# A change to a kernel

A Trainium2 kernel in raw Bass. Each change is traced through the code before it is run; then its result is given, and at the end why.

## The inputs

From the reference program:

~~~python
D_MODEL = 1024
BATCH = 1
SEQ = 2048
DEPTH = 1
CHUNK = 64
CONV_CH = 512
CONV_HEADS = 8
CONV_WIDTH = 31
SSM_CH = 512
SSM_GROUP_CH = 16
SSM_GROUPS = SSM_CH // SSM_GROUP_CH
SSM_STATE = 64
D_MIX = CONV_CH + SSM_CH
D_IN = 2 * CONV_CH + SSM_CH
N_EXPERTS = 64
TOP_K = 8
N_ROUTE_GROUPS = 8
TOPK_ROUTE_GROUPS = 4
D_EXPERT = 256
ROUTED_SCALE = 2.5
MOE_BLOCK = 128
NORM_EPS = 1e-6
kernel_name = 'hymba_conformer_s5_moe_block'
_drawn_inputs = setup_inputs
def setup_inputs(seed: int = 0) -> dict:
    key = jax.random.key(seed)
    ks = iter(jax.random.split(key, 40))
    f32 = jnp.float32
    def nrm(shape, scale):
        return jax.random.normal(next(ks), shape, f32) * scale
    def gain(shape):
        return 1.0 + nrm(shape, 0.05)
    L = DEPTH
    G, P, H = SSM_GROUPS, SSM_STATE, SSM_GROUP_CH
    inp = {}
    inp['x'] = nrm((BATCH, SEQ, D_MODEL), 1.0)
    inp['c'] = nrm((BATCH, D_MODEL), 1.0)
    inp['w_ada'] = nrm((L, D_MODEL, 6 * D_MODEL), D_MODEL ** -0.5)
    inp['b_ada'] = nrm((L, 6 * D_MODEL), 0.02)
    inp['g_pre_mix'] = gain((L, D_MODEL))
    inp['g_post_mix'] = gain((L, D_MODEL))
    inp['w_in'] = nrm((L, D_MODEL, D_IN), D_MODEL ** -0.5)
    inp['conv_w'] = nrm((L, CONV_WIDTH, 1, CONV_CH), CONV_WIDTH ** -0.5)
    inp['conv_b'] = nrm((L, CONV_CH), 0.02)
    inp['conv_ln_g'] = gain((L, CONV_CH))
    inp['conv_ln_b'] = nrm((L, CONV_CH), 0.02)
    inp['ssm_a_re'] = -0.5 + nrm((L, G, P), 0.01)
    inp['ssm_a_im'] = jnp.broadcast_to(jnp.pi * jnp.arange(P, dtype=f32), (L, G, P)) + nrm((L, G, P), 0.01)
    inp['ssm_log_dt'] = jax.random.uniform(next(ks), (L, G), f32, minval=math.log(0.001), maxval=math.log(0.1))
    inp['ssm_b_re'] = nrm((L, G, P, H), (2 * H) ** -0.5)
    inp['ssm_b_im'] = nrm((L, G, P, H), (2 * H) ** -0.5)
    inp['ssm_c_re'] = nrm((L, G, H, P), (2 * P) ** -0.5)
    inp['ssm_c_im'] = nrm((L, G, H, P), (2 * P) ** -0.5)
    inp['ssm_d'] = nrm((L, SSM_CH), 1.0)
    inp['ssm_w_glu'] = nrm((L, SSM_CH, SSM_CH), SSM_CH ** -0.5)
    inp['ssm_b_glu'] = nrm((L, SSM_CH), 0.02)
    inp['g_out_conv'] = gain((L, CONV_CH))
    inp['g_out_ssm'] = gain((L, SSM_CH))
    inp['w_out'] = nrm((L, D_MIX, D_MODEL), D_MIX ** -0.5)
    inp['g_pre_ffn'] = gain((L, D_MODEL))
    inp['g_post_ffn'] = gain((L, D_MODEL))
    inp['w_router'] = nrm((L, D_MODEL, N_EXPERTS), D_MODEL ** -0.5)
    inp['b_router'] = nrm((L, N_EXPERTS), 0.01)
    inp['we_gate'] = nrm((L, N_EXPERTS, D_MODEL, D_EXPERT), D_MODEL ** -0.5)
    inp['we_up'] = nrm((L, N_EXPERTS, D_MODEL, D_EXPERT), D_MODEL ** -0.5)
    inp['we_down'] = nrm((L, N_EXPERTS, D_EXPERT, D_MODEL), D_EXPERT ** -0.5)
    inp['ws_gate'] = nrm((L, D_MODEL, D_EXPERT), D_MODEL ** -0.5)
    inp['ws_up'] = nrm((L, D_MODEL, D_EXPERT), D_MODEL ** -0.5)
    inp['ws_down'] = nrm((L, D_EXPERT, D_MODEL), D_EXPERT ** -0.5)
    return inp
def setup_inputs(seed=0):
    import zlib
    import numpy as np
    out = dict(_drawn_inputs(seed))
    spreads = {}
    factors = {'ssm_a_re': 5.791, 'ssm_b_glu': 2.85}
    for name, (base, spread) in spreads.items():
        noise = np.random.default_rng([zlib.crc32(name.encode()), seed]).standard_normal(out[name].shape)
        drawn = base * np.exp(spread * noise) if base else spread * noise
        out[name] = __import__('jax').numpy.asarray(drawn.astype(out[name].dtype))
    for name, factor in factors.items():
        out[name] = (out[name] * factor).astype(out[name].dtype)
    return out
~~~

## The kernel

This version passes the check below. Parts that the changes do not touch are left out, as marked.

~~~python
from contextlib import ExitStack
import numpy as np
import concourse.bass as bass
from concourse import mybir
ALU = mybir.AluOpType
ACT = mybir.ActivationFunctionType
AX = mybir.AxisListType
F32 = mybir.dt.float32
F32R = mybir.dt.float32r
BF16 = mybir.dt.bfloat16
I32 = mybir.dt.int32
U32 = mybir.dt.uint32
P = 128
T, D = 2048, 1024
KD = D // P
NH = 2
HT = T // NH
TPH = HT // P
NT = T // P
# ... lines 20 to 25 left out
G, HG, S = 32, 16, 64
NPR = G // 2
E, TOPK, NG, TOPG = 64, 8, 8, 4
DE = 256
FE = DE // P
BLK = 128
NB = (T * TOPK + E * (BLK - 1)) // BLK + 1
NB += NB % 2
NROW = NB + 2
NCOL = NB + 4
EPS = 1e-6
AREA = 50104
# ... lines 38 to 43 stand in the diff
        self.eng, self.sem, self.n = eng, sem, 0
    def add(self, ins):
        ins.then_inc(self.sem, 1)
# ... lines 47 to 50 left out
    def do(self, *instructions):
        for ins in instructions:
            self.add(ins)
        self.sync()
def numbered(keys):
    return {k: n for n, k in enumerate(keys)}
def build(nc, A, out):
    ctx = ExitStack()
    with ctx:
        def sb(name, shape, dt=F32):
            return ctx.enter_context(nc.sbuf_tensor(name, shape, dt))
        def sem(name):
            return ctx.enter_context(nc.semaphore(name))
        def dram(name, shape, dt=F32):
            return nc.dram_tensor(name, shape, dt).ap()
        mod_d = dram("mod_d", [6, D])
# ... lines 67 to 69 left out
        x1_d = dram("x1_d", [T, D])
        h2_d = dram("h2_d", [T + BLK, D])
        acc_d = dram("acc_d", [T + BLK, D])
        rows_d = dram("rows_d", [P * NCOL, 2])
        be_d = dram("be_d", [3 * P], I32)
        with nc.sbuf_tensor("arena", [P, AREA], F32) as arena:
            pass
        with ExitStack() as low:
            raw = low.enter_context(nc.sbuf_tensor("raw", [P, 2 * WSLOT], F32))
            whi = low.enter_context(nc.sbuf_tensor("whi", [P, 2 * WSLOT], F32R))
            wlo = low.enter_context(nc.sbuf_tensor("wlo", [P, 2 * WSLOT], F32R))
            with nc.sbuf_tensor("ws_raw", [P, WC], F32) as ws_raw:
                pass
            xhi, xlo = (low.enter_context(nc.sbuf_tensor(n, [P, D], F32R)) for n in ("xhi", "xlo"))
# ... lines 84 to 86 left out
        def cut(n):
# ... lines 88 to 90 left out
            return arena[:, a:a + n]
        big0 = cut(8192)
        us = cut(4096)
        ut = cut(4096)
# ... lines 95 to 104 left out
        UT = ut.rearrange("p (g c) -> p g c", g=G)
        GA = ut.rearrange("p (q i c) -> p q i c", q=CT, i=CH)
# ... lines 107 to 117 left out
        xb = xbr.rearrange("p (s n) -> p s n", s=3)
# ... lines 119 to 135 left out
        st = sb("st", [P, 64])
# ... lines 137 to 139 left out
        seg = bo
        segb = [ytok, ly]
        psm = ctx.enter_context(nc.psum_tensor("psm", [P, 8, 512], F32))
# ... lines 143 to 148 stand in the diff
        s_ada_in0 = sem("ada_in0")
        s_ada_in1 = sem("ada_in1")
        s_small_in = sem("small_in")
# ... lines 152 to 194 left out
        s_h2_ready = sem("h2_ready")
        s_h2_out0 = sem("h2_out0")
        s_h2_out1 = sem("h2_out1")
        s_ws_lo = sem("ws_lo")
        s_xg_in0 = sem("xg_in0")
        s_xg_in1 = sem("xg_in1")
        s_y_act = sem("y_act")
# ... lines 202 to 217 stand in the diff
        s_const_ok = sem("const_ok")
        s_nat_ready = sem("nat_ready")
        s_csig_ok = sem("csig_ok")
# ... lines 221 to 263 left out
        s_whi_ready = sem("whi_ready")
        s_rows_back = sem("rows_back")
        s_fs_ready = sem("fs_ready")
        s_dve_step = sem("dve_step")
        s_v_ready = sem("v_ready")
        s_bn_ready = sem("bn_ready")
        s_row_ready = sem("row_ready")
        s_ro_ready = sem("ro_ready")
# ... lines 272 to 285 stand in the diff
        s_ya_out = sem("ya_out")
        tpk = []
        mmk = []
# ... lines 289 to 333 left out
        wada = [us.rearrange("p (k n) -> p k n", k=KD), ut.rearrange("p (k n) -> p k n", k=KD)]
# ... lines 335 to 339 left out
        first = [(nar[:, 0:S], A["ssm_a_re"][0]), (nar[:, S:P], A["ssm_a_re"][0]),
                 (nai[:, 0:S], A["ssm_a_im"][0]), (nai[:, S:P], A["ssm_a_im"][0]),
                 (ndt[:, 0:1], A["ssm_log_dt"][0].unsqueeze(1)),
# ... lines 343 to 359 left out
        V, SC, TE, PO, SY = nc.vector, nc.scalar, nc.tensor, nc.gpsimd, nc.sync
# ... lines 361 to 364 left out
        ob = ut[:, 0:1024]
        h2b = ut[:, 1024:3072].rearrange("p (s n) -> p s n", s=2)
        junk = ut[:, 3072:4096]
# ... lines 368 to 370 left out
        def cut2(size, shape=None, dt=F32, base=tabs, **kw):
            a = cur[0]
            cur[0] += size
            r = base[:, a:a + size]
            if dt is not F32:
                r = r.bitcast(dt)
            return r.rearrange(shape, **kw) if shape else r
        wr = cut2(512, "p (k e) -> p k e", k=KD)
        scores, biased, bm, rep, pen, rbias = (cut2(64) for _ in range(6))
        v8 = cut2(64, "p (g m) -> p g m", g=NG)
        cmpa, cmpb = (cut2(64, "p (g m) -> p g m", g=NG) for _ in range(2))
        gs, rank, gm, gp, t8 = (cut2(8) for _ in range(5))
        gsum = cut2(8)
        selbf = cut2(512, "p (i e) -> p i e", dt=BF16, i=NT)
        selcum = cut2(544, "p (i e) -> p i e", dt=BF16, i=NT + 1)
# ... lines 386 to 400 stand in the diff
        cur[0] = 2816
        W = work
        rinit = cut2(2 * NCOL, "p (b w) -> p b w", base=W, w=2)
        tabl = cut2(2 * NCOL, "p (b w) -> p b w", base=W, w=2)
        pint = cut2(64, dt=I32, base=W)
        bep = cut2(3, base=W)
        bei = cut2(3, dt=I32, base=W)
        bidx = cut2(2, base=W)
        mint = cut2(1, dt=I32, base=W)
        idxg = [cut2(1, dt=U32, base=W) for _ in range(2)]
        nbi = cut2(1, dt=I32, base=W)
        nbm = cut2(1, dt=I32, base=W)
        idxs = cut2(1, dt=U32, base=W)
        assert cur[0] <= 3904, cur[0]
        bof = bo.rearrange("p a n -> p (a n)")
        berow = bof[0:1, 0:3 * P].bitcast(I32)
# ... lines 417 to 419 left out
        n_split, n_come, n_base = (ly[0:1, NROW + n * E:NROW + (n + 1) * E].bitcast(I32) for n in range(3))
        ordi, splits = (ytok[0:1, n * NROW:(n + 1) * NROW].bitcast(I32) for n in range(2))
        xg = [xbr[:, 0:1024], xbr[:, 1024:2048]]
        XH, XL = (a[:, :].rearrange("p (k t) -> p k t", k=KD) for a in (xhi, xlo))
        HH, HL = (a[:, :].rearrange("p (f t) -> p f t", f=FE) for a in (hhi, hlo))
# ... lines 425 to 430 stand in the diff
            if h == 1:
                sgk += [("ln", 0, i) for i in range(TPH)]
# ... lines 433 to 438 left out
        def _(sp):
            for dst, src in first:
                SY.dma_start(dst, src, allow_slow_non_contiguous=True).then_inc(s_par_in, 16)
            for n in range(12):
# ... lines 443 to 447 left out
                if n == 1:
                    for dst, src in small:
                        SY.dma_start(dst, src, allow_slow_non_contiguous=True).then_inc(s_small_in, 16)
                if n >= 1:
                    sp.wait_ge(s_seg_ok, n)
                    SY.dma_start(modf[(n - 1) * 512:n * 512].unsqueeze(0), seg[0:1, (n - 1) % 2, :]).then_inc([s_mod_out0, s_mod_out1][(n - 1) % 2], 16)
            sp.wait_ge(s_seg_ok, 12)
            SY.dma_start(modf[11 * 512:12 * 512].unsqueeze(0), seg[0:1, 1, :]).then_inc(s_mod_out1, 16)
# ... lines 456 to 467 left out
            SY.dma_start(xb[:, 2, :], A["g_pre_mix"][0].partition_broadcast(P)).then_inc(s_rows_in, 16)
            xin = [s_x_in0, s_x_in1, s_x_in2]
            def load_x(n):
# ... lines 471 to 475 left out
                SY.dma_start(xb[:, n % 3, :], x_t[n]).then_inc(xin[n % 3], 16)
# ... lines 477 to 545 left out
            def load_w(base, gate, up, down, number, split=None):
# ... lines 547 to 559 left out
                SY.dma_start(raw[:, bass.ds(base + WG, FE * D)].rearrange("p (k f) -> p k f", k=FE),
                             down.rearrange("(k p) f -> p k f", p=P)).then_inc(s_wdown_in, 16)
            def load_expert(n, number):
                e = sp.value_load(berow[0:1, bass.ds(n + 2 * P, 1)], min_val=0, max_val=E - 1)
                base, split = (n & 1) * WSLOT, None
                if not isinstance(n, int):
                    split, number, base = (sp.value_load(a[:, bass.ds(n, 1)], min_val=m, max_val=t)
                                           for a, m, t in ((n_split, 1, E), (n_come, 16, 16 * E), (n_base, 0, WSLOT)))
                load_w(base, A["we_gate"][0, bass.ds(e, 1)].rearrange("a k f -> (a k) f"),
                       A["we_up"][0, bass.ds(e, 1)].rearrange("a k f -> (a k) f"),
                       A["we_down"][0, bass.ds(e, 1)].rearrange("a k f -> (a k) f"), number, split)
# ... lines 571 to 574 left out
            SY.dma_start(gu[:, :, 0, :], A["ws_gate"][0, 0:D // 2].rearrange("(k p) f -> p k f", p=P)).then_inc(s_ws_in, 16)
            SY.dma_start(gu[:, :, 1, :], A["ws_up"][0, 0:D // 2].rearrange("(k p) f -> p k f", p=P)).then_inc(s_ws_in, 16)
            for w in range(2):
                sp.wait_ge([s_bo_out0, s_bo_out1][w], 16 * (len(bok) // 2))
            def load_tile(i):
# ... lines 580 to 586 left out
                SY.dma_start(xb[:, i % 2, :], x_t[i]).then_inc([s_xs_in0, s_xs_in1][i % 2], 16)
            sp.wait_ge(s_zero_ok, 1)
            SY.dma_start(h2_d[T:T + BLK, :], xb[:, 2, :]).then_inc(s_h2z_out, 16)
            SY.dma_start(acc_d[T:T + BLK, :], xb[:, 2, :]).then_inc(s_h2z_out, 16)
            load_tile(0)
            load_tile(1)
            for i in range(NT):
                sp.wait_ge(s_x1_ready, i + 1)
                SY.dma_start(x1_d[i * P:(i + 1) * P, :], xb[:, i % 2, :]).then_inc([s_x1_out0, s_x1_out1][i % 2], 16)
                sp.wait_ge(s_h2_ready, i + 1)
# ... lines 597 to 599 left out
                if i == 5:
                    sp.wait_ge(s_ws_lo, 1)
                    SY.dma_start(gu[:, :, 0, :], A["ws_gate"][0, D // 2:D].rearrange("(k p) f -> p k f", p=P)).then_inc(s_ws_in, 16)
                    SY.dma_start(gu[:, :, 1, :], A["ws_up"][0, D // 2:D].rearrange("(k p) f -> p k f", p=P)).then_inc(s_ws_in, 16)
# ... lines 604 to 610 left out
            def load_rows(b, w):
                SY.dma_start(xg[w], h2_d[bass.ds(b * BLK, BLK), :]).then_inc([s_xg_in0, s_xg_in1][w], 16)
            def store_y(b, w):
                sp.wait_ge(s_y_act, b + 1)
                SY.dma_start(acc_d[bass.ds(b * BLK, BLK), :], yb[w]).then_inc([s_y_out0, s_y_out1][w], 16)
            def step_rows(b, w):
                sp.wait_ge(s_xt_full, b + 2)
                load_rows(b + 3, 1 - w)
# ... lines 619 to 624 stand in the diff
            load_rows(3, 1)
            step_rows(1, 1)
            with sp.Fori(2, 6, 2) as b:
                step_rows(b, 0)
                step_rows(b + 1, 1)
            sp.wait_ge(s_be_back, 16)
# ... lines 631 to 638 left out
            for i in range(12, 15):
                SY.dma_start(xps[i], x1_d[i * P:(i + 1) * P, :]).then_inc(s_xp_in, 16)
            nexp = sp.value_load(mint[0:1, 0:1], min_val=TOPK, max_val=E)
            with sp.Fori(2, nexp) as n:
                load_expert(n, 0)
            nexp = sp.value_load(mint[0:1, 0:1], min_val=TOPK, max_val=E)
            for i in range(12):
                if i == 0:
                    sp.wait_ge(s_wlo_ready, nexp)
                    sp.wait_ge(s_wlow_ready, nexp)
# ... lines 649 to 668 stand in the diff
                if n >= banks:
                    pe.wait_ge(free, n - banks + 1)
                return ring[n % banks]
# ... lines 672 to 715 left out
            def to_hT(h):
                for i in range(TPH):
                    n = h * TPH + i
                    pe.wait_ge(s_xn_ready, n + 1)
                    for c in range(2):
                        b = take_tp(("hT", h, i, c))
                        for k in range(4):
                            m = TE.transpose(b[:, k * P:(k + 1) * P], xb[:, n % 3, (4 * c + k) * P:(4 * c + k + 1) * P], ident[:, :])
# ... lines 724 to 828 left out
            def turn_h2(i):
                pe.wait_ge(s_h2_ready, i + 1)
# ... lines 831 to 877 left out
            TE.matmul(psm[:, 1, DE:DE + E], oneb[:, :], selcum[:, NT, :], start=True, stop=True).then_inc(s_pos_full, 1)
# ... lines 879 to 952 left out
        def _(act):
            ch = Chain(act, s_act_step)
            act.wait_ge(s_par_in, 16 * NFIRST)
            SC.activation(csig[:, :], ccol[:, :], ACT.Sigmoid).then_inc(s_csig_ok, 1)
            ch.do(SC.activation(ndt[:, 1:2], ndt[:, 0:1], ACT.Exp))
            SC.mul(ndt[:, 2:3], ndt[:, 1:2], 8.0).then_inc(s_dt_ready, 1)
# ... lines 959 to 967 left out
            SC.copy(nden, nar).then_inc(s_nat_trig, 1)
            xin = [s_x_in0, s_x_in1, s_x_in2]
            def to_hT(h):
                def square(n):
# ... lines 972 to 976 left out
                    SC.activation(work[:, 2048:3072], xb[:, n % 3, :], ACT.Square, accum_out=st[:, n:n + 1]).then_inc(s_sq_ready, 1)
                def evac(i):
                    for c in range(2):
                        n = TPN["hT", h, i, c]
                        act.wait_ge(s_tp_full, n + 1)
                        SC.copy(hT[:, 4 * c:4 * c + 4, i * P:(i + 1) * P], tp[n % 2].rearrange("p (k t) -> p k t", k=4)).then_inc(s_tp_free, 1)
# ... lines 983 to 985 left out
                for i in range(TPH):
# ... lines 987 to 990 left out
                    SC.activation(xb[:, n % 3, :], xb[:, n % 3, :], ACT.Copy, scale=st[:, 32 + n:33 + n]).then_inc(s_xr_ready, 1)
# ... lines 992 to 994 left out
            def z_ssm(h):
                for j in range(CH):
                    n = MMN["zs", h, j]
                    act.wait_ge(s_mm_full, n + 1)
                    SC.copy(U[:, :, j, :], mm[n % 2].rearrange("p (g h) -> p g h", g=G)).then_inc(s_mm_free, 1)
            def u_transposed(h):
                for n in range(8):
                    k = TPN["UT", h, n]
                    act.wait_ge(s_tp_full, k + 1)
                    SC.copy(ut[:, n * 512:(n + 1) * 512], tp[k % 2]).then_inc(s_tp_free, 1)
            def z_conv(h):
                for q in range(CT):
                    for b in range(2):
# ... lines 1008 to 1013 left out
                        SC.copy(v[:, q, PAD + b * 512:PAD + (b + 1) * 512], mm[n % 2]).then_inc(s_mm_free, 1)
# ... lines 1015 to 1018 left out
                        SC.activation(sg[k % 2], mm[(n + 1) % 2], ACT.Sigmoid).then_inc(s_mm_free, 1)
            def outputs(h):
                for n in range(8):
# ... lines 1022 to 1024 left out
                    SC.activation(o, mm[k % 2].rearrange("p (g i h) -> p g i h", g=4, i=CH), ACT.Gelu_apprx_tanh).then_inc(s_mm_free, 1)
            def g_transposed(h):
                for q in range(CT):
                    for c in range(2):
# ... lines 1029 to 1031 left out
                        SC.copy(o, tp[n % 2].rearrange("p (i c) -> p i c", i=4)).then_inc(s_tp_free, 1)
            def glu(h):
                for b in range(2):
                    for q in range(CT):
# ... lines 1036 to 1039 left out
                        SC.activation(sg[k % 2], mm[n % 2], ACT.Sigmoid, bias=col[:, 3, q:q + 1]).then_inc(s_mm_free, 1)
            def norm_turns(h):
                for i in range(TPH + 1):
                    if i < TPH:
# ... lines 1044 to 1047 left out
                        SC.copy(ytok[:, :], tp[n % 2]).then_inc(s_tp_free, 1)
                    if i >= 1:
# ... lines 1050 to 1058 left out
                        SC.activation(sg[k % 2], ly[:, :], ACT.Sigmoid).then_inc(s_ly_full, 1)
# ... lines 1060 to 1070 left out
            def square_mix(i):
# ... lines 1072 to 1074 left out
                SC.activation(us[:, 2048:3072], us[:, (i % 2) * 1024:(i % 2 + 1) * 1024], ACT.Square).then_inc(s_sqm_ready, 1)
            square_mix(0)
            for i in range(NT + 2):
                c0 = 16 * (i % 2)
                if i < NT:
# ... lines 1080 to 1083 left out
                    SC.activation(ob, psm[:, 0:2, :].rearrange("p a n -> p (a n)"), ACT.Copy, scale=st[:, c0 + 2:c0 + 3]).then_inc(s_oa_ready, 1)
                if i + 1 < NT:
                    square_mix(i + 1)
                if i >= 2:
# ... lines 1088 to 1090 left out
                    SC.copy(us[:, 3072:4096], psm[:, 2:4, :].rearrange("p a n -> p (a n)")).then_inc(s_h2t_free, 1)
                if i < NT:
# ... lines 1093 to 1095 left out
                    SC.activation(junk, ob, ACT.Square, accum_out=st[:, c0 + 4:c0 + 5]).then_inc(s_so_ready, 1)
                if i >= 2:
# ... lines 1098 to 1100 left out
                    SC.activation(scores, psm[:, 7, 0:E], ACT.Sigmoid).then_inc(s_sc_ready, 1)
                if i in (5, 10, 15):
                    n = i // 5 - 1
                    act.wait_ge(s_ws_in, (32, 64, 80)[n])
                    SC.copy(whi[:, WSLOT + n * WC:WSLOT + (n + 1) * WC], wsr).then_inc(s_ws_hi, 1)
                if i < NT:
                    act.wait_ge(s_x1_ready, i + 1)
                    act.wait_ge(s_so_ready, i + 1)
                    SC.activation(junk, xb[:, i % 2, :], ACT.Square, accum_out=st[:, c0 + 7:c0 + 8]).then_inc(s_s1_ready, 1)
            def rows_high(b):
                act.wait_ge(s_xt_full, b + 1)
                SC.copy(xhi[:, :], psm[:, 2:4, :].rearrange("p a n -> p (a n)")).then_inc(s_xt_high, 1)
            def sig(b):
                act.wait_ge(s_gu_full, b + 1)
                SC.activation(sigb, psm[:, 0, 0:DE], ACT.Sigmoid).then_inc(s_sig_ready, 1)
            def out(b, w, stored=None, added=None):
# ... lines 1117 to 1121 left out
                SC.copy(yb[w], psm[:, 4:6, :].rearrange("p a n -> p (a n)")).then_inc(s_y_act, 1)
            def h_high(b):
                act.wait_ge(s_ht_full, b + 1)
                SC.copy(hhi[:, :], psm[:, 1, 0:DE]).then_inc(s_ht_high, 1)
# ... lines 1126 to 1133 stand in the diff
            def step(b, w):
                sig(b)
                rows_high(b + 1)
                out(b - 1, 1 - w, stored=((b - 1) >> 1) * 16)
                h_high(b)
            def routed_step(b, w, stored=None):
                f = act.value_load(splits[0:1, bass.ds(b - NT, 1)], min_val=0, max_val=1)
                o = act.value_load(ordi[0:1, bass.ds(b - NT, 1)], min_val=1, max_val=E)
                with act.If(f > 0):
                    split_high((o & 1) * WSLOT, (o + 1) * 16)
# ... lines 1144 to 1150 left out
                with act.If(f > 0):
                    split_high_down((o & 1) * WSLOT, (o + 1) * 16)
# ... lines 1153 to 1173 left out
            split_high(WSLOT, 32)
            step(NT, 0)
            split_high_down(WSLOT, 32)
            act.wait_ge(s_br_ready, 1)
            routed_step(NT + 1, 1, stored=NT * 8)
            nb = act.value_load(nbi[0:1, 0:1], min_val=TOPK, max_val=NB)
            with act.Fori(NT + 2, nb + NT, 2) as b:
                routed_step(b, 0)
# ... lines 1182 to 1193 stand in the diff
            tt, ts, stt = V.tensor_tensor, V.tensor_scalar, V.scalar_tensor_tensor
            do, add, sync = ch.do, ch.add, ch.sync
            def got(key):
# ... lines 1197 to 1203 left out
            for mul_, o in ((1.0, nr_), (float(CH), nn)):
                do(ts(nt1, nth, mul_, None, ALU.mult))
                do(ts(nt2, nt1, 1.0 / (2 * np.pi), MAGIC, ALU.mult, ALU.add))
                do(ts(nt2, nt2, MAGIC, None, ALU.subtract))
# ... lines 1208 to 1210 left out
            V.tensor_copy(nt3.rearrange("g (j h) -> g j h", j=CH),
                          nd[:, 0:HG].unsqueeze(1).to_broadcast([G, CH, HG])).then_inc(s_nat_angle, 1)
# ... lines 1213 to 1221 left out
            do(tt(nki, nt1, nt2, ALU.subtract), tt(nkr, nkr, nden, ALU.mult))
# ... lines 1223 to 1231 left out
            def powers():
                do(V.memset(L[:, 0, 0, :], 1.0), V.memset(L[:, 1, 0, :], 0.0), V.memset(last[:, :, :], 0.0))
                t = [PT[0][:, n * G:(n + 1) * G] for n in range(4)]
                for k in range(1, CH + 1):
                    do(tt(t[0], L[:, 0, k - 1], LR_, ALU.mult), tt(t[1], L[:, 1, k - 1], LI_, ALU.mult),
                       tt(t[2], L[:, 0, k - 1], LI_, ALU.mult), tt(t[3], L[:, 1, k - 1], LR_, ALU.mult))
                    do(tt(L[:, 0, k], t[0], t[1], ALU.subtract), tt(L[:, 1, k], t[2], t[3], ALU.add))
# ... lines 1239 to 1246 left out
            def inputs():
                dve.wait_ge(s_small_in, 16 * NSMALL)
                do(ts(X2[0:S], X2[0:S], -1.0, None, ALU.mult))
                kr, ki = (a.unsqueeze(2).to_broadcast([P, G, HG]) for a in (KR, KI))
# ... lines 1251 to 1253 left out
                do(tt(BB1, t[0], t[1], ALU.add), tt(BB2, t[2], t[3], ALU.subtract), V.memset(R[:, :, CH:, :], 0.0))
                do(ts(CN[:, 0, :, S:P], CN[:, 0, :, S:P], -1.0, None, ALU.mult))
                V.tensor_copy(ndt[:, 3:4], ndt[:, 0:1]).then_inc(s_c_ready, 1)
            def input_powers(ks):
                for k in ks:
                    t = [PT[2 * (k % 2)][:, 0:512].rearrange("p (g h) -> p g h", g=G), PT[2 * (k % 2) + 1][:, 0:512].rearrange("p (g h) -> p g h", g=G)]
                    do(tt(t[0], BB1, L[:, 0, k].unsqueeze(2).to_broadcast([P, G, HG]), ALU.mult),
                       tt(t[1], BB2, L[:, 1, k].unsqueeze(2).to_broadcast([P, G, HG]), ALU.mult))
# ... lines 1262 to 1322 left out
            stt(arow, arow, 1.0, xb[:, 2, :], ALU.add, ALU.mult).then_inc(s_arow_ready, 1)
# ... lines 1324 to 1396 left out
            def choose(i):
# ... lines 1398 to 1407 left out
                do(V.tensor_reduce(rank, cmpa, AX.X, ALU.add))
# ... lines 1409 to 1411 left out
                do(tt(b3(bm), b3(biased), gm.unsqueeze(2).to_broadcast([P, NG, 8]), ALU.mult))
                do(tt(b3(bm), b3(bm), gp.unsqueeze(2).to_broadcast([P, NG, 8]), ALU.add))
# ... lines 1414 to 1417 left out
                do(tt(selcum[:, i + 1, :], selcum[:, i, :], selbf[:, i, :], ALU.add), V.tensor_reduce(gsum[:, 0:1], pen, AX.X, ALU.add))
# ... lines 1419 to 1422 left out
            for i in range(NT + 2):
                c0 = 16 * (i % 2)
                if i < NT:
                    dve.wait_ge(s_ss_full, i + 1)
                    ts(st[:, c0:c0 + 2], psm[:, 6, 0:2], 1.0 / CC, EPS, ALU.mult, ALU.add).then_inc(s_ssn_ready, 1)
                    dve.wait_ge(s_ob_full, i + 1)
                    dve.wait_ge(s_oa_ready, i + 1)
                    stt(ob, psm[:, 4:6, :].rearrange("p a n -> p (a n)"), st[:, c0 + 3:c0 + 4], ob, ALU.mult, ALU.add).then_inc(s_o_ready, 1)
                    dve.wait_ge(s_ro_ready, i + 1)
                    stt(ob, ob, st[:, c0 + 6:c0 + 7], rows[:, 0], ALU.mult, ALU.mult).then_inc(s_t_ready, 1)
# ... lines 1433 to 1436 left out
                    stt(h2b[:, i % 2, :], xb[:, i % 2, :], st[:, c0 + 9:c0 + 10], rows[:, 1], ALU.mult, ALU.mult).then_inc(s_ha_ready, 1)
                if i >= 2:
                    choose(i - 2)
                if i in (6, 11, 16):
                    n = i // 5 - 1
                    dve.wait_ge(s_ws_hi, n + 1)
                    tt(wlo[:, WSLOT + n * WC:WSLOT + (n + 1) * WC], wsr, whi[:, WSLOT + n * WC:WSLOT + (n + 1) * WC], ALU.subtract).then_inc(s_ws_lo, 1)
            dve.wait_ge(s_sel_ready, NT)
            def counts():
                dve.wait_ge(s_pos_full, 1)
                do(ts(cnti, psm[:, 1, DE:DE + E], float(BLK - 1), None, ALU.add))
                do(ts(cnti, cnti, 7, None, ALU.arith_shift_right))
                do(V.tensor_copy(nbf, cnti))
                do(V.tensor_tensor_scan(pend, ones64, nbf, 0.0, ALU.mult, ALU.add))
                do(tt(basef, pend, nbf, ALU.subtract), V.tensor_copy(pint, pend))
                do(ts(nbi, pint[:, E - 1:E], 1, None, ALU.add))
                do(ts(nbi, nbi, 1, None, ALU.arith_shift_right))
                do(ts(nbi, nbi, 2.0, None, ALU.mult))
                do(ts(nbm, nbi, -1.0, None, ALU.add))
                do(ts(basef, basef, float(BLK), 1.0, ALU.mult, ALU.add))
                dve.wait_ge(s_rinit_ready, 1)
                for c in range(2):
                    do(ts(cntf, pend, bidx[:, c:c + 1], None, ALU.is_le))
                    do(V.tensor_reduce(bep[:, c:c + 1], cntf, AX.X, ALU.add))
                do(ts(cntf, nbf, 0.5, None, ALU.is_gt))
                do(V.tensor_tensor_scan(cntf, ones64, cntf, 0.0, ALU.mult, ALU.add))
                do(V.tensor_copy(mf, cntf[0:1, E - 1:E]), V.tensor_copy(mint[0:1, :], cntf[0:1, E - 1:E]),
                   ts(nbf, cntf, bidx[:, 0:1], None, ALU.is_le))
                do(V.tensor_reduce(bep[:, 2:3], nbf, AX.X, ALU.add))
                do(ts(bep, bep, float(E - 1), None, ALU.min))
                V.tensor_copy(bei, bep).then_inc(s_cnt_ready, 1)
            def positions():
                do(tt(DD, psm[:, 6:8, :].rearrange("p a (i e) -> p (a i) e", e=E), basef.unsqueeze(1).to_broadcast([P, NT, E]), ALU.add))
                do(tt(DD, DD, selall, ALU.mult))
                for i in range(NT):
                    add(V.max(d8[:, i, :], DD[:, i, :]))
                sync()
# ... lines 1474 to 1487 stand in the diff
                do(tt(news[:, 1:NROW], bef[:, 1:NROW], bef[:, 0:NROW - 1], ALU.not_equal))
                do(V.tensor_tensor_scan(ordf, rone, news, 0.0, ALU.mult, ALU.add))
# ... lines 1490 to 1497 stand in the diff
            def hidden(b, w):
                dve.wait_ge(s_sig_ready, b + 1)
                tt(htmp, psm[:, 0, 0:DE], sigb, ALU.mult).then_inc(s_hm_ready, 1)
                dve.wait_ge(s_hm_ready, b + 1)
                stt(hs, htmp, w, psm[:, 0, DE:2 * DE], ALU.mult, ALU.mult).then_inc(s_h_full, 1)
            def h_low(b):
# ... lines 1504 to 1513 stand in the diff
                rows_low(b + 1)
                h_low(b)
            def routed_step(b):
# ... lines 1517 to 1523 stand in the diff
                step(b)
                steps[b]()
            with dve.Fori(len(steps), NT - 1) as b:
# ... lines 1527 to 1533 stand in the diff
            with dve.Fori(NT + 1, nb + NT) as b:
# ... lines 1535 to 1541 stand in the diff
                    dve.wait_ge(s_xp_in, 16 * (NT - 1))
                if i == NT - 1:
                    dve.wait_ge(s_xp_in, 16 * NT)
                tt(x, x, xps[i], ALU.add).then_inc(s_fo_ready, 1)
        @blk.gpsimd
        def _(pool):
# ... lines 1548 to 1551 left out
            do(PO.affine_select(out=ident[:, :], in_=ident[:, :], compare_op=ALU.not_equal, fill=1.0, base=0, pattern=[[-1, P]], channel_multiplier=1),
               PO.affine_select(out=tri[:, :], in_=tri[:, :], compare_op=ALU.is_gt, fill=0.0, base=0, pattern=[[1, P]], channel_multiplier=-1),
               PO.affine_select(out=sel8[:, :, :], in_=sel8[:, :, :], compare_op=ALU.is_gt, fill=0.0, base=0, pattern=[[1, NG], [-1, NG]], channel_multiplier=0))
            PO.memset(st[:, 63:64], 0.0).then_inc(s_const_ok, 1)
# ... lines 1556 to 1558 left out
            def to_h(h):
                for i in range(TPH):
                    n = h * TPH + i
                    pool.wait_ge(s_sq_ready, n + 1)
                    rsqrt(st[:, 32 + n:33 + n], st[:, 16 + n:17 + n], st[:, n:n + 1], D, s_stat_ready)
# ... lines 1564 to 1566 left out
                    x = xb[:, n % 3, :]
                    do(PO.tensor_tensor(x, x, arow, ALU.mult))
                    PO.tensor_tensor(x, x, brow, ALU.add).then_inc(s_xn_ready, 1)
            def gate(h):
                for q in range(CT):
                    for b in range(2):
# ... lines 1573 to 1576 left out
                        PO.memset(st[:, 62:63], 0.0).then_inc(s_sg_free, 1)
                        PO.memset(st[:, 61:62], 0.0).then_inc(s_v_ready, 1)
# ... lines 1579 to 1583 left out
            def glu(h):
                for b in range(2):
                    for q in range(CT):
# ... lines 1587 to 1590 left out
                        PO.memset(st[:, 62:63], 0.0).then_inc(s_sg_free, 1)
                        PO.memset(st[:, 61:62], 0.0).then_inc(s_bo_full, 1)
            def norm(h):
                def finish(i):
# ... lines 1595 to 1598 left out
                    PO.memset(st[:, 62:63], 0.0).then_inc(s_sg_free, 1)
                    PO.memset(st[:, 61:62], 0.0).then_inc(s_bo_full, 1)
                for i in range(TPH):
                    k = h * TPH + i
                    pool.wait_ge(s_bn_ready, k + 1)
                    do(PO.tensor_scalar(st[:, 48:49], bn[:, 7:8], EPS, None, ALU.add))
                    do(PO.tensor_tensor(st[:, 49:50], st[:, 48:49], mhalf[:, :], ALU.pow))
                    if k:
                        pool.wait_ge(s_tp_full, (TPN["LB", h, i - 1] if i else TPN["LB", 0, TPH - 1]) + 1)
                    PO.tensor_scalar(yn, ytok[:, :], bn[:, 6:7], st[:, 49:50], ALU.subtract, ALU.mult).then_inc(s_yn_ready, 1)
# ... lines 1609 to 1617 left out
            do(PO.memset(xb[:, 2, :], 0.0))
            PO.memset(st[:, 61:62], 0.0).then_inc(s_zero_ok, 1)
            norm(1)
            pool.wait_ge(s_small_in, 16 * NSMALL)
            pool.wait_ge(s_wout_in, 16 * KD)
# ... lines 1623 to 1628 stand in the diff
                for f in range(2):
                    m = PO.tensor_tensor(st[:, c0 + 2 + f:c0 + 3 + f], st[:, c0 + f:c0 + f + 1], mhalf[:, :], ALU.pow)
                    if f == 0:
# ... lines 1632 to 1635 left out
                rsqrt(st[:, c0 + 6:c0 + 7], st[:, c0 + 5:c0 + 6], st[:, c0 + 4:c0 + 5], D, s_ro_ready)
                pool.wait_ge(s_t_ready, i + 1)
                pool.wait_ge([s_xs_in0, s_xs_in1][i % 2], 16 * (i // 2 + 1))
                x = xb[:, i % 2, :]
                PO.tensor_tensor(x, x, ob, ALU.add).then_inc(s_x1_ready, 1)
                pool.wait_ge(s_s1_ready, i + 1)
                rsqrt(st[:, c0 + 9:c0 + 10], st[:, c0 + 8:c0 + 9], st[:, c0 + 7:c0 + 8], D, s_r1_ready)
# ... lines 1643 to 1667 stand in the diff
            def hold():
                PO.tensor_tensor(st[:, 60:61], mhalf[:, :], mhalf[:, :], ALU.add)
            def gather(b, n, w):
                pool.wait_ge(s_xt_full, b - 1)
                PO.tensor_copy(idxg[w], tabl[:, bass.ds(b - NT, 1), 0].bitcast(U32)).then_inc(s_idx_ready, 1)
                pool.wait_ge(s_idx_ready, n)
                hold()
                PO.indirect_dma_start(xg[w], None, h2_d, bass.IndirectOffsetOnAxis(idxg[w], 0)).then_inc([s_xr_in0, s_xr_in1][w], 16)
            def split_low(slot, number):
                pool.wait_ge(s_whi_ready, number)
                PO.tensor_tensor(wlo[:, bass.ds(slot + WG, FE * D)], raw[:, bass.ds(slot + WG, FE * D)],
                                 whi[:, bass.ds(slot + WG, FE * D)], ALU.subtract).then_inc(s_wlow_ready, 1)
            def add_block(b, w):
                PO.tensor_copy(idxs, tabl[:, bass.ds(b - NT, 1), 0].bitcast(U32)).then_inc(s_idy_ready, 1)
# ... lines 1682 to 1684 left out
                PO.indirect_dma_start(acc_d, bass.IndirectOffsetOnAxis(idxs, 0), yb[w], None, compute_op=ALU.add).then_inc(s_ya_out, 16)
            def step(b, w, first=False):
                f = pool.value_load(splits[0:1, bass.ds(b - NT, 1)], min_val=0, max_val=1)
                o = pool.value_load(ordi[0:1, bass.ds(b - NT, 1)], min_val=1, max_val=E)
                gather(b + 3, b - (NT - 4), 1 - w)
                if not first:
                    pool.wait_ge(s_ya_out, (b - (NT + 1)) * 16)
# ... lines 1692 to 1707 stand in the diff
            with pool.Fori(NT + 2, nb + NT, 2) as b:
                step(b, 0)
                step(b + 1, 1)
            nb = pool.value_load(nbi[0:1, 0:1], min_val=TOPK, max_val=NB)
            before = pool.value_load(nbm[0:1, 0:1], min_val=TOPK - 1, max_val=NB)
            pool.wait_ge(s_ya_out, before * 16)
            PO.tensor_tensor(st[:, 59:60], mhalf[:, :], mhalf[:, :], ALU.add).then_inc(s_y_free, 1)
            add_block(nb + (NT - 1), 1)
            pool.wait_ge(s_ya_out, nb * 16)
            PO.tensor_tensor(st[:, 58:59], mhalf[:, :], mhalf[:, :], ALU.add)
            pool.wait_ge(s_xr_in0, nb * 8 + 32)
            PO.tensor_tensor(st[:, 57:58], mhalf[:, :], mhalf[:, :], ALU.add)
            pool.wait_ge(s_xr_in1, nb * 8 + 16)
            PO.tensor_tensor(st[:, 56:57], mhalf[:, :], mhalf[:, :], ALU.add).then_inc(s_y_free, 1)
            for i in range(NT):
                pool.wait_ge(s_fs_ready, i + 1)
                rsqrt(st[:, 32 + i:33 + i], st[:, 16 + i:17 + i], st[:, i:i + 1], D, s_fr_ready)
# ... lines 1725 to 1728 left out
def kernel(**inputs):
# ... lines 1730 to 1739 left out
    out = nc.dram_tensor("out_0_dram", (1, T, D), _mybir.dt.float32, kind="ExternalOutput").ap()
# ... lines 1741 to 1743 left out
~~~

## The check

Each version is built for the chip and then run in the instruction-level simulator with its race detector on. The run must end, and the outputs must be finite and agree with the reference within bounds. A version can fail by a data race, a semaphore race, a deadlock, NaN or inf, wrong values, a read of memory that it has not written, or a refusal by the build. The simulator fills memory that was never written with NaN and refuses most reads of bytes that still belong to an earlier tile. The race detector takes semaphore waits and drains, with what follows from them, as order. Queue order serves between TensorE's matmuls and transposes, except in the row-tile case below; on another engine it does not order a compute instruction's write after an earlier compute instruction's read, whatever the distance. It also counts as data races, when nothing orders them, two engines on one PSUM bank and 32-partition quadrant, reads included; two matmuls from different row tiles of one tiling mode into one bank and quadrant; and two Pool instructions in which different Q7 cores both read or both write the same 16 partitions, the cores being counted from each operand's start partition. A wait on an engine's compute instruction covers its earlier compute instructions. Most reads of SBUF or PSUM bytes last written under another tensor's name are refused, padding included.

## Change 1, to the kernel above

~~~diff
--- before.py
+++ after.py
@@ -38,6 +38,9 @@
 BIG = 1e30
 WG = 2 * KD * DE
 WSLOT = WG + FE * D
+NGC = 4
+GC = WG // NGC
+NSP = NGC + 1
 WC = WSLOT // 3
 class Chain:
     def __init__(self, eng, sem):
@@ -143,6 +146,14 @@
         mm = [psm[:, b, :] for b in (0, 1)]
         tp = [psm[:, b, :] for b in (2, 3)]
         dv = [psm[:, b, :] for b in (4, 5, 6, 7)]
+        s_fin_in0 = sem("fin_in0")
+        s_fin_in1 = sem("fin_in1")
+        s_fin_in2 = sem("fin_in2")
+        s_fin_in3 = sem("fin_in3")
+        s_fin_in4 = sem("fin_in4")
+        s_fin_in5 = sem("fin_in5")
+        s_fin_in6 = sem("fin_in6")
+        s_fin_in7 = sem("fin_in7")
         s_par_in = sem("par_in")
         s_dv_full = sem("dv_full")
         s_seg_ok = sem("seg_ok")
@@ -202,16 +213,13 @@
         s_y_out0 = sem("y_out0")
         s_y_out1 = sem("y_out1")
         s_xt_full = sem("xt_full")
+        s_cnt_ready = sem("cnt_ready")
+        s_be_out = sem("be_out")
         s_be_back = sem("be_back")
         s_xp_in = sem("xp_in")
         s_y_free = sem("y_free")
-        s_fin_in0 = sem("fin_in0")
-        s_fin_in1 = sem("fin_in1")
-        s_fin_in2 = sem("fin_in2")
-        s_fin_out0 = sem("fin_out0")
-        s_fin_out1 = sem("fin_out1")
-        s_fin_out2 = sem("fin_out2")
         s_fo_ready = sem("fo_ready")
+        s_fin_out = sem("fin_out")
         s_tp_free = sem("tp_free")
         s_mm_free = sem("mm_free")
         s_dv_free = sem("dv_free")
@@ -272,14 +280,12 @@
         s_t_ready = sem("t_ready")
         s_r1_ready = sem("r1_ready")
         s_rinit_ready = sem("rinit_ready")
-        s_cnt_ready = sem("cnt_ready")
         s_pay_ready = sem("pay_ready")
         s_hm_ready = sem("hm_ready")
         s_fr_ready = sem("fr_ready")
         s_ft_ready = sem("ft_ready")
         s_pool_step = sem("pool_step")
         s_rinit_out = sem("rinit_out")
-        s_be_out = sem("be_out")
         s_disp_out = sem("disp_out")
         s_idx_ready = sem("idx_ready")
         s_idy_ready = sem("idy_ready")
@@ -386,15 +392,15 @@
         selall = cut2(1024, "p (i e) -> p i e", i=NT)
         gwall = cut2(1024, "p (i e) -> p i e", i=NT)
         DD = ut[:, 0:1024].rearrange("p (i e) -> p i e", i=NT)
-        eqb = ut[:, 1024:2048].rearrange("p (i e) -> p i e", i=NT)
+        eqb = ut[:, 3072:4096].rearrange("p (i e) -> p i e", i=NT)
         d8 = cut2(128, "p (i k) -> p i k", i=NT)
-        w8 = cut2(128, "p (i k) -> p i k", i=NT)
         qi = cut2(128, dt=I32)
         bi = cut2(128, dt=I32)
         bf_ = cut2(128)
         qf = cut2(128)
         di = cut2(128, dt=U32)
         pay = cut2(256, "p (n w) -> p n w", n=P)
+        pay4 = pay.rearrange("p (i k) w -> p i k w", i=NT)
         cntf, nbf, pend, basef, ones64 = (cut2(64) for _ in range(5))
         cnti = cut2(64, dt=I32)
         assert cur[0] <= 8192, cur[0]
@@ -425,6 +431,8 @@
         yb = [work[:, 0:1024], xbr[:, 2048:3072]]
         sigb, htmp, hs = (work[:, 1024 + n * DE:1024 + (n + 1) * DE] for n in range(3))
         wsr = ws_raw[:, :]
+        fin = [arena[:, 2 * WSLOT + i * D:2 * WSLOT + (i + 1) * D] for i in range(NT)]
+        fin_in = [s_fin_in0, s_fin_in1, s_fin_in2, s_fin_in3, s_fin_in4, s_fin_in5, s_fin_in6, s_fin_in7]
         xps = [arena[:, i * D:(i + 1) * D] for i in range(12)] + [rows[:, 1], rows[:, 2], work[:, 1792:2816], arena[:, 0:D]]
         sgk, bok = [], []
         for h in range(NH):
@@ -619,6 +627,10 @@
                 store_y(b - 1, 1 - w)
             load_rows(0, 0)
             load_rows(1, 1)
+            sp.wait_ge(s_cnt_ready, 1)
+            SY.dma_start(be_d.rearrange("(t p) -> p t", p=P), bei, allow_slow_non_contiguous=True).then_inc(s_be_out, 16)
+            sp.wait_ge(s_be_out, 16)
+            SY.dma_start(berow, be_d.unsqueeze(0)).then_inc(s_be_back, 16)
             sp.wait_ge(s_xt_full, 1)
             load_rows(2, 0)
             sp.wait_ge(s_xt_full, 2)
@@ -649,20 +661,16 @@
                 SY.dma_start(xps[i], x1_d[i * P:(i + 1) * P, :]).then_inc(s_xp_in, 16)
             nb = sp.value_load(nbi[0:1, 0:1], min_val=TOPK, max_val=NB)
             sp.wait_ge(s_y_free, nb + 1)
-            fin_in = [s_fin_in0, s_fin_in1, s_fin_in2]
-            fin_out = [s_fin_out0, s_fin_out1, s_fin_out2]
-            for i in range(NT + 2):
-                if i < NT:
-                    if i >= 3:
-                        sp.wait_ge(fin_out[i % 3], 16 * (i // 3))
-                    SY.dma_start(xb[:, i % 3, :], acc_d[i * P:(i + 1) * P, :]).then_inc(fin_in[i % 3], 16)
-                if i >= 2:
-                    sp.wait_ge(s_fo_ready, i - 1)
-                    if i == 2:
-                        SY.dma_start(xps[15], x1_d[15 * P:16 * P, :]).then_inc(s_xp_in, 16)
-                    SY.dma_start(out[0, (i - 2) * P:(i - 1) * P, :], xb[:, (i - 2) % 3, :]).then_inc(fin_out[(i - 2) % 3], 16)
-            for w in range(3):
-                sp.wait_ge(fin_out[w], 16 * len(range(w, NT, 3)))
+            for i in range(NT):
+                if i >= 8:
+                    sp.wait_ge(fin_in[i % 8], 16)
+                SY.dma_start(fin[i], acc_d[i * P:(i + 1) * P, :]).then_inc(fin_in[i % 8], 16)
+            for i in range(NT):
+                sp.wait_ge(s_fo_ready, i + 1)
+                SY.dma_start(out[0, i * P:(i + 1) * P, :], fin[i]).then_inc(s_fin_out, 16)
+                if i == 0:
+                    SY.dma_start(xps[15], x1_d[15 * P:16 * P, :]).then_inc(s_xp_in, 16)
+            sp.wait_ge(s_fin_out, 16 * NT)
         @blk.tensor
         def _(pe):
             def take(ring, n, full, free, banks):
@@ -1126,8 +1134,8 @@
             def split_high(slot, number):
                 act.wait_ge(s_wgate_in, number)
                 act.wait_ge(s_wup_in, number)
-                for c in range(2):
-                    SC.copy(whi[:, bass.ds(slot + c * WC, WC)], raw[:, bass.ds(slot + c * WC, WC)]).then_inc(s_whi_ready, 1)
+                for c in range(NGC):
+                    SC.copy(whi[:, bass.ds(slot + c * GC, GC)], raw[:, bass.ds(slot + c * GC, GC)]).then_inc(s_whi_ready, 1)
             def split_high_down(slot, number):
                 act.wait_ge(s_wdown_in, number)
                 SC.copy(whi[:, bass.ds(slot + WG, WC)], raw[:, bass.ds(slot + WG, WC)]).then_inc(s_whi_ready, 1)
@@ -1182,12 +1190,11 @@
                 routed_step(b + 1, 1)
             nb = act.value_load(nbi[0:1, 0:1], min_val=TOPK, max_val=NB)
             out(nb + (NT - 1), 1, added=act.value_load(nbm[0:1, 0:1], min_val=TOPK - 1, max_val=NB))
-            fin_in = [s_fin_in0, s_fin_in1, s_fin_in2]
             for i in range(NT):
-                act.wait_ge(fin_in[i % 3], 16 * (i // 3 + 1))
+                act.wait_ge(fin_in[i % 8], 16 * (i // 8 + 1))
                 if i:
                     act.wait_ge(s_fs_ready, i)
-                SC.activation(yb[0], xb[:, i % 3, :], ACT.Square, accum_out=st[:, i:i + 1]).then_inc(s_fs_ready, 1)
+                SC.activation(yb[0], fin[i], ACT.Square, accum_out=st[:, i:i + 1]).then_inc(s_fs_ready, 1)
         @blk.vector
         def _(dve):
             ch = Chain(dve, s_dve_step)
@@ -1474,14 +1481,14 @@
             def weights(k):
                 do(tt(eqb, DD, d8[:, :, k:k + 1].to_broadcast([P, NT, E]), ALU.is_equal))
                 do(tt(eqb, eqb, gwall, ALU.mult))
-                do(V.tensor_reduce(w8[:, :, k], eqb, AX.X, ALU.add))
+                V.tensor_reduce(pay4[:, :, k, 1], eqb, AX.X, ALU.add).then_inc(s_pay_ready, 1)
+                dve.wait_ge(s_pay_ready, k + 1)
             def addresses():
                 d = d8.rearrange("p i k -> p (i k)")
                 do(ts(qi, d, -1.0, None, ALU.add))
                 do(ts(bi, qi, 7, None, ALU.arith_shift_right), ts(qi, qi, BLK - 1, None, ALU.bitwise_and))
                 do(V.tensor_copy(bf_, bi), V.tensor_copy(qf, qi))
                 do(stt(di, qf, float(NCOL), bf_, ALU.mult, ALU.add))
-                V.tensor_copy(pay[:, :, 1], w8.rearrange("p i k -> p (i k)")).then_inc(s_pay_ready, 1)
             def block_rows():
                 dve.wait_ge(s_be_back, 16)
                 do(V.tensor_copy(bef, berow[0:1, 0:NROW]), V.memset(rone, 1.0), V.memset(news[:, 0:1], 1.0))
@@ -1490,8 +1497,11 @@
                 do(ts(bef, ordf, mf, None, ALU.is_lt), ts(rone, ordf, mf, None, ALU.min))
                 do(tt(bef, bef, news, ALU.mult), V.tensor_copy(ordi, rone))
                 V.tensor_copy(splits, bef).then_inc(s_br_ready, 1)
-            steps = [counts, positions, lambda: [weights(k) for k in range(4)], lambda: [weights(k) for k in range(4, 8)],
-                     addresses, block_rows]
+            counts()
+            positions()
+            addresses()
+            weights(0)
+            steps = [lambda k=k: weights(k) for k in range(1, TOPK)] + [block_rows]
             def rows_low(b):
                 dve.wait_ge(s_xt_high, b + 1)
                 tt(xlo[:, :], psm[:, 2:4, :].rearrange("p a n -> p (a n)"), xhi[:, :], ALU.subtract).then_inc(s_xt_ready, 1)
@@ -1504,10 +1514,10 @@
                 dve.wait_ge(s_ht_high, b + 1)
                 tt(hlo[:, :], psm[:, 1, 0:DE], hhi[:, :], ALU.subtract).then_inc(s_ht_ready, 1)
             def split_low(slot, number):
-                for c in range(2):
+                for c in range(NGC):
                     dve.wait_ge(s_whi_ready, number + c + 1)
-                    m = tt(wlo[:, bass.ds(slot + c * WC, WC)], raw[:, bass.ds(slot + c * WC, WC)],
-                           whi[:, bass.ds(slot + c * WC, WC)], ALU.subtract)
+                    m = tt(wlo[:, bass.ds(slot + c * GC, GC)], raw[:, bass.ds(slot + c * GC, GC)],
+                           whi[:, bass.ds(slot + c * GC, GC)], ALU.subtract)
                 m.then_inc(s_wlo_ready, 1)
             def step(b, w=1.0):
                 hidden(b, w)
@@ -1517,7 +1527,7 @@
                 f = dve.value_load(splits[0:1, bass.ds(b - NT, 1)], min_val=0, max_val=1)
                 o = dve.value_load(ordi[0:1, bass.ds(b - NT, 1)], min_val=1, max_val=E)
                 with dve.If(f > 0):
-                    split_low((o & 1) * WSLOT, o * 3)
+                    split_low((o & 1) * WSLOT, o * NSP)
                 step(b, tabl[:, bass.ds(b - NT, 1), 1])
             rows_low(0)
             for b in range(len(steps)):
@@ -1527,7 +1537,7 @@
                 step(b)
             split_low(0, 0)
             step(NT - 1)
-            split_low(WSLOT, 3)
+            split_low(WSLOT, NSP)
             step(NT, tabl[:, 0, 1:2])
             dve.wait_ge(s_br_ready, 1)
             nb = dve.value_load(nbi[0:1, 0:1], min_val=TOPK, max_val=NB)
@@ -1535,7 +1545,7 @@
                 routed_step(b)
             for i in range(NT):
                 dve.wait_ge(s_fr_ready, i + 1)
-                x = xb[:, i % 3, :]
+                x = fin[i]
                 stt(x, x, st[:, 32 + i:33 + i], rows[:, 3], ALU.mult, ALU.mult).then_inc(s_ft_ready, 1)
                 dve.wait_ge(s_ft_ready, i + 1)
                 if i == 0:
@@ -1623,6 +1633,16 @@
             for k in range(KD):
                 PO.tensor_scalar(wout[:, k, :], wout[:, k, :], gout[:, k:k + 1], None, ALU.mult).then_inc(s_wout_ready, 1)
             pool.wait_ge(s_row_ready, 1)
+            do(PO.iota(rinit[:, :, 0].bitcast(I32), pattern=[[0, NCOL]], base=T, channel_multiplier=1),
+               PO.memset(rinit[:, :, 1], 0.0),
+               PO.iota(bidx.bitcast(I32), pattern=[[P, 2]], base=0, channel_multiplier=1),
+               PO.iota(n_split, pattern=[[1, E]], base=-1, channel_multiplier=0),
+               PO.iota(n_come, pattern=[[16, E]], base=0, channel_multiplier=0),
+               PO.iota(n_base, pattern=[[0, E // 2], [WSLOT, 2]], base=0, channel_multiplier=0),
+               PO.iota(pay[:, :, 0].bitcast(I32).rearrange("p (i k) -> p i k", i=NT), pattern=[[P, NT], [0, TOPK]], base=0, channel_multiplier=1))
+            do(PO.tensor_copy(bidx, bidx.bitcast(I32)))
+            PO.memset(st[:, 61:62], 0.0).then_inc(s_rinit_ready, 1)
+            PO.dma_start(rows_d.rearrange("(p b) w -> p b w", p=P), rinit).then_inc(s_rinit_out, 16)
             for i in range(NT):
                 c0 = 16 * (i % 2)
                 pool.wait_ge(s_ssn_ready, i + 1)
@@ -1643,25 +1663,12 @@
                 pool.wait_ge(s_ha_ready, i + 1)
                 h2 = h2b[:, i % 2, :]
                 PO.tensor_tensor(h2, h2, rows[:, 2], ALU.add).then_inc(s_h2_ready, 1)
-            pool.wait_ge(s_h2_ready, NT)
-            do(PO.iota(rinit[:, :, 0].bitcast(I32), pattern=[[0, NCOL]], base=T, channel_multiplier=1),
-               PO.memset(rinit[:, :, 1], 0.0),
-               PO.iota(bidx.bitcast(I32), pattern=[[P, 2]], base=0, channel_multiplier=1),
-               PO.iota(n_split, pattern=[[1, E]], base=-1, channel_multiplier=0),
-               PO.iota(n_come, pattern=[[16, E]], base=0, channel_multiplier=0),
-               PO.iota(n_base, pattern=[[0, E // 2], [WSLOT, 2]], base=0, channel_multiplier=0))
-            do(PO.tensor_copy(bidx, bidx.bitcast(I32)))
-            PO.memset(st[:, 61:62], 0.0).then_inc(s_rinit_ready, 1)
-            PO.dma_start(rows_d.rearrange("(p b) w -> p b w", p=P), rinit).then_inc(s_rinit_out, 16)
-            pool.wait_ge(s_cnt_ready, 1)
-            PO.dma_start(be_d.rearrange("(t p) -> p t", p=P), bei, allow_slow_non_contiguous=True).then_inc(s_be_out, 16)
-            pool.wait_ge(s_be_out, 16)
-            PO.dma_start(berow, be_d.unsqueeze(0)).then_inc(s_be_back, 16)
-            pool.wait_ge(s_pay_ready, 1)
-            do(PO.iota(pay[:, :, 0].bitcast(I32).rearrange("p (i k) -> p i k", i=NT), pattern=[[P, NT], [0, TOPK]], base=0, channel_multiplier=1))
             pool.wait_ge(s_rinit_out, 16)
-            for n in range(NT * TOPK):
-                PO.indirect_dma_start(rows_d, bass.IndirectOffsetOnAxis(di[:, n:n + 1], 0), pay[:, n, :], None).then_inc(s_disp_out, 16)
+            for k in range(TOPK):
+                pool.wait_ge(s_pay_ready, k + 1)
+                for i in range(NT):
+                    n = i * TOPK + k
+                    PO.indirect_dma_start(rows_d, bass.IndirectOffsetOnAxis(di[:, n:n + 1], 0), pay[:, n, :], None).then_inc(s_disp_out, 16)
             pool.wait_ge(s_disp_out, 16 * NT * TOPK)
             PO.dma_start(tabl, rows_d.rearrange("(p b) w -> p b w", p=P)).then_inc(s_rows_back, 16)
             pool.wait_ge(s_rows_back, 16)
@@ -1692,16 +1699,16 @@
                     PO.tensor_tensor(st[:, 59:60], mhalf[:, :], mhalf[:, :], ALU.add).then_inc(s_y_free, 1)
                 add_block(b - 1, 1 - w)
                 with pool.If(f > 0):
-                    split_low((o & 1) * WSLOT, (o + 1) * 3)
+                    split_low((o & 1) * WSLOT, (o + 1) * NSP)
             gather(NT, 1, 0)
             gather(NT + 1, 2, 1)
-            split_low(0, 3)
+            split_low(0, NSP)
             gather(NT + 2, 3, 0)
             for w in range(2):
                 pool.wait_ge([s_y_out0, s_y_out1][w], NT * 8)
             PO.tensor_tensor(st[:, 58:59], mhalf[:, :], mhalf[:, :], ALU.add).then_inc(s_y_free, 1)
             gather(NT + 3, 4, 1)
-            split_low(WSLOT, 6)
+            split_low(WSLOT, 2 * NSP)
             pool.wait_ge(s_br_ready, 1)
             step(NT + 1, 1, first=True)
             nb = pool.value_load(nbi[0:1, 0:1], min_val=TOPK, max_val=NB)
~~~

### Trace

1. Hunks, in diff order.
 - Constants: NGC=4, GC=1024, NSP=5.
 - Semaphores: fin_in grows to eight, the three fin_out become one, cnt_ready and be_out move.
 - `eqb` moves to `ut[:, 3072:4096]`, `w8` goes, `pay4` views `pay`.
 - `fin` is 16 tiles at arena column 12288 and up.
 - SP issues the be_d round trip, and the final loads and stores are rewritten.
 - `split_high` has four chunks, and the final ACT loop reads `fin`.
 - `weights` reduces into `pay4`. `counts`, `positions`, `addresses` and `weights(0)` run before `rows_low(0)`, and `steps` has 8 entries.
 - `split_low` waits scale by NSP, and the DVE final loop uses `fin`.
 - Pool iotas, `rinit` and its DMA move before the mix loop, and dispatch runs k-major.

2. Constants. WG = 2·8·256 = 4096, WSLOT = 4096+2048 = 6144, WC = 2048, GC = 1024. Four chunks cover 4096 columns, exactly the old two of 2048. The down copy still covers WG..WG+2048. The names are consistent.

3. s_whi_ready. ACT raises it 4 for gate/up and 1 for down, 5 per expert. DVE `split_low(0, 0)` waits 1..4 and Pool `split_low(0, NSP)` waits 5. The next expert has `split_low(WSLOT, NSP)` at 6..9 and Pool at 10. In the loop DVE waits o·5+1..o·5+4 and Pool (o+1)·5. With o=2 these are 11..14 and 15. Only ACT increments it, in order. s_wlo_ready is still raised once per expert, on the last chunk, so SP's `wait_ge(s_wlo_ready, nexp)` keeps its meaning. PE's waits are left out.

4. Does DVE deadlock by running `counts` first? It waits s_pos_full, s_rinit_ready and then nothing of the blocks. Pool raises rinit_ready before the mix loop, after `wait_ge(s_row_ready, 1)`, on which it already waited. The s_pos_full matmul comes in the PE text before the long remainder; the exact place of the surrounding block code is left out. The printed order gives it no dependence on `rows_low(0)`.

5. SP's be_d trip: SP issues rows 0 and 1, waits cnt_ready 1, stores `bei`, waits 16, loads `berow`. DVE reaches cnt_ready without any row load. `bo` was drained by SP's own bo_out waits. SP reads n_split, n_come and n_base from `ly`, written by Pool. Previously the Pool-issued DMA carried that order. Now Pool's `do` precedes rinit_ready, DVE waits on that before cnt_ready, and SP waits cnt_ready. The chain closes.

6. Longer schedule: weights(7) follows step(6) and block_rows follows step(7). SP's printed loop runs b = 2..5 before `wait_ge(s_be_back, 16)`, loading rows up to 8 and storing y up to 4. If a hidden wait there needs br_ready or rows_back, can DVE finish step(7)? `rows_low(8)` needs row 8, loaded. `h_low(7)` needs ACT's `h_high(7)`, after `out(6)`, which needs y4 stored: done. Thus DVE reaches weights(7) and block_rows with no further SP work. The count fits with no slack.

7. PSUM. `counts` reads bank 1 columns 256..319. PE next writes bank 1 for the block-0 transposed h, only after `hidden(0)` on DVE, which now follows `counts`. ACT's bank 1 read `h_high(0)` is later still. `positions` reads banks 6 and 7; the printed block readers use banks 0 to 5. ACT's last bank 7 read is before sc_ready and so before sel_ready. No bank is met by two engines unordered.

8. `eqb` at ut 3072:4096 is ACT's `junk`. ACT's last write there is the Square with s1_ready for i=15; Pool waits s1_ready 16, raises r1_ready, and DVE's `h2b` product for i=15 uses st[:, c0+9] from it. DVE's later write is after it. The old place, 1024:2048, was `h2b` slot 0, which SP may still be storing; the new place avoids it. `DD` over `ob` is last read by Pool's x1 add and ACT's so_ready Square, both earlier in that chain.

9. `weights(k)`: mult under `do`, then the reduce into `pay4[:, :, k, 1]`, [P,16] with stride 16 words, raises pay_ready. `wait_ge(s_pay_ready, k + 1)` comes before eqb is rewritten. SBUF fp32 operands are legal. Pool waits k+1 and dispatches n = i·8+k for 16 i; 8·16 = 128 DMAs reach 16·128 on disp_out. `di` was finished by `addresses` before weights(0), so the wait covers it. Column 0 of `pay` was written by Pool's iota under `do`. Different words, so later reduces do not touch columns being read by earlier DMAs.

10. `ut` stays live until step 6. Does ACT overwrite it through whi slot 0? The printed DVE `split_low(0, 0)` belongs just before step(NT-1), and the printed ACT code shows `split_high(WSLOT, 32)` before step(NT). The ACT call for slot 0 is left out, but its neighbours put it around block 15, while ACT's `h_high(b)` depends on DVE's `hidden(b)` for every earlier block.

11. Pool's moved iotas write `rinit` and `bidx` in work 2816 and up, `ly`, and `pay` in `tabs`. They follow norm(1), in which Pool consumed the ACT results made from `ly`, and row_ready from DVE. The printed mix loop uses us, ut, xb, st and rows, not work. Earlier users of `tabs` are left out. Overlapping cores: every iota starts at partition 0. The removed h2_ready wait had Pool waiting on its own loop; later waits are rinit_out and pay_ready.

12. Final tiles. `fin` spans 12288..28672; `xps` 0..11 ends at 12288, so they meet without overlap. The span overlies whi and part of wlo if raw starts at column 0. SP waits s_y_free nb+1; Pool reaches that after ya_out nb·16, after y_act of the last block, after PE's last matmul. PE's weight reads and the splits before them are covered. Data are written under `arena` and read under `arena`.

13. fin_in: i=8 waits 16 on fin_in0 before the second DMA; i=15 likewise on fin_in7. ACT waits 16 then 32. No mixed fills. s_fin_out is waited only at 256, the full total. xps[15] overwrites xps[0] after fo_ready 1, when DVE has read it; DVE waits 256 on xp_in at i=15, and SP issues that load at i=0. The Trainium skill's DMA page warns of one semaphore shared by DMAs in flight; on s_fin_out only the full total is used.

14. Weighing: no printed line yields a fault. The riskiest access is Pool's early write of `pay`, `rinit` and `ly`, closed as far as printed by norm(1) and `pool.wait_ge(s_row_ready, 1)`; a hidden earlier reader of those bytes that these do not order would be a data race. The forecast is a pass.

Verdict before the run: it passes the check (chance of passing: 77 in 100).

### Result

The version passed the check.

## Why change 1 passed

A near version failed with a data race:

~~~text
RaceCondition: Single-core race (core 0)
WRITE(arena) without proper synchronization with prior op READ(arena) that updates h2_out0 to 128, but this WRITE only waited on h2_out0 >= 112. The prior op is SDMA packets on HWDGE queue of SP (qSPDynamicHW) engines 0,1,2,3,4,5,6,7,8,9,10,11,12,13,14,15 (#226 on engine 0).
Prior Instruction I-485 :  SP DMACopy wait:S[h2_ready]>=15 out=[dt.float32@h2_d_set+1835008:[[1024, 128], [1, 1024]]] in=[dt.float32@arena_set+13312:[[50104, 128], [1, 1024]]] queue=qSPDynamicHW mode=Copy oob_is_err=True cce_op=AluOpType.bypass single_packet=False ant_dge_precooked=True  update:S[h2_out0]+=16
[cut]
~~~

From that version to this one:

~~~diff
--- before.py
+++ after.py
@@ -393,5 +393,5 @@
         gwall = cut2(1024, "p (i e) -> p i e", i=NT)
         DD = ut[:, 0:1024].rearrange("p (i e) -> p i e", i=NT)
-        eqb = ut[:, 1024:2048].rearrange("p (i e) -> p i e", i=NT)
+        eqb = ut[:, 3072:4096].rearrange("p (i e) -> p i e", i=NT)
         d8 = cut2(128, "p (i k) -> p i k", i=NT)
         qi = cut2(128, dt=I32)
~~~

The easiest place to break was `eqb`. The change runs `weights(0)` after the mix loop, behind only `counts`, `positions` and `addresses`, and before `rows_low(0)`, and its first instruction overwrites `eqb`.

In the near version `eqb` was `ut[:, 1024:2048]`, the same bytes as `h2b` slot 0. The message's read starts at arena column 13312 = 8192 + 4096 + 1024 (big0, us, then 1024 into ut). It is SP's store of tile 14 (`h2_d_set+1835008`, 1835008 = 14·128·1024). That store is the eighth on h2_out0 and raises it to 128. The write had only waited for 112, seven stores. The writer is not printed in the cut message, but the only line that differs places `eqb`, and the first write of `eqb` is DVE's `is_equal` product in `weights(0)`. The message shows the rule: to a compute instruction that writes the same bytes, a store from SBUF is a read until the writer knows it complete, and the wait for 112 did not show that for this store.

The pass holds because `eqb` is now `ut[:, 3072:4096]`, which is `junk`. No printed DMA of the mix loop reads it; the final store of `fin[3]`, which covers the same bytes, comes after all the blocks. ACT's last Square there raises s_s1_ready to 16; Pool's `pool.wait_ge(s_s1_ready, i + 1)` precedes the s_r1_ready increment. DVE's wait on that value is in left-out lines.

In the kernel before the change `eqb` had the old place, but `weights` began only at `steps[2]`. By then rows of h2_d had come back through SP and PE, likely after SP awaited the h2 stores in left-out lines.

On a chip. No chip run of this version is shown, and a pass in the simulator leaves that open.

The trace in hindsight. Step 8 decided it: it named `h2b` slot 0 as bytes "which SP may still be storing" and followed `junk` to s1_ready 16. The near run confirms that hazard.

Step 11 is false in "The printed mix loop uses us, ut, xb, st and rows": it also uses `scores` and the rest of `choose`'s tables in tabs, and `wsr`, `whi` and `wlo`. Step 14 ranks Pool's early write as the riskiest access; no run shown tests that ranking, and the near run fails on `eqb` instead.

Steps 4, 7 and 10 lean on left-out PE or ACT lines, step 8 on DVE's unprinted r1_ready wait, step 11 on unseen users of tabs. The pass settles these doubts for the checker.

To carry over. When work that uses a scratch area is moved earlier, check each SP store that still reads those bytes: the compute instruction that writes them needs a wait, direct or inherited, that shows the last store complete, as 128 would here and the 112 used for slot reuse does not.
